# Two-layer conditioned transformer trunk with convolution, attention and feed-forward branches

A Trainium2 kernel in Tile, and a series of changes to it. Each change is traced through the code, then its result is given.

The kernel keeps 256 latent and 256 context tokens in SBUF as eight `x` tiles of 128 channels and runs two layers over them. PE forms most products from high and low F32R parts with `mm3`, ACT and DVE evacuate PSUM and do most of the elementwise work, and SP streams the weight units into the "raw" slots, from which ACT and DVE fill "whi" and "wlo". PSUM is divided into four "main" banks, two "sc" banks, one "pt" bank and one "po" bank. Generators such as the attention's `run` and the conditioning sums are advanced by `slot()` between and inside the matmul groups. Tile derives the semaphores from reads and writes, while `tc.issue_after` and the `queue` list add issue order where the code asks for it.

## The inputs

The reference program's inputs, by name, type and shape:

~~~text
x: float32 [1, 256, 1024]
c: float32 [1, 1024]
ctx: float32 [1, 256, 1024]
c_ctx: float32 [1024]
w_ada: float32 [2, 1024, 6144]
b_ada: float32 [2, 6144]
norm1_g: float32 [2, 1024]
w_in: float32 [2, 1024, 4608]
conv_dw: float32 [2, 31, 512]
conv_dw_b: float32 [2, 512]
conv_ln_g: float32 [2, 512]
conv_ln_b: float32 [2, 512]
w_conv_out: float32 [2, 512, 1024]
na_rpb: float32 [2, 8, 15, 31]
w_na_out: float32 [2, 512, 1024]
w_out: float32 [2, 1024, 1024]
norm2_g: float32 [2, 1024]
w_up: float32 [2, 1024, 5632]
ffn_dw: float32 [2, 3, 5632]
ffn_dw_b: float32 [2, 5632]
w_down: float32 [2, 2816, 1024]
final_norm_g: float32 [1024]
~~~

## The kernel

This version passes the check below. Parts that the changes do not touch are left out, as marked.

~~~python
from contextlib import ExitStack
import concourse.bass as bass
import concourse.tile as tile
from concourse import mybir
from concourse._compat import with_exitstack
from concourse.masks import make_identity
F32 = mybir.dt.float32
F32R = mybir.dt.float32r
BF16 = mybir.dt.bfloat16
AF = mybir.ActivationFunctionType
ALU = mybir.AluOpType
AX = mybir.AxisListType
P = 128
D = 1024
KD = D // P
DEPTH = 2
S = 256
GW = 64
HEADS = 8
HD = 64
CONV = 512
KC = CONV // P
TAPS = 31
PAD = TAPS // 2
FFN = 2816
KF = FFN // P
EPS = 1e-6
MASKED = -1.0e30
UW = 1024
LAT, CTX = slice(0, S), slice(S, 2 * S)
BADA, N1G, DW, DWB, LNG, LNB, N2G, FDW, FDB, NPAR = 0, 48, 56, 180, 184, 188, 192, 200, 332, 376
U_GLU0, U_V, U_IN, U_NA, U_CO, U_WO, U_UP, U_DN = 0, 2, 6, 36, 40, 44, 52, 96
NU = 118
T_GLU, T_Q, T_K, T_GATE = 0, 6, 10, 14
SWAP16 = [(i + 16) % 32 for i in range(32)]
@with_exitstack
def trunk(ctx: ExitStack, tc: tile.TileContext, xt, cvec, crow, wall, wada, params, bias_t, rope_t, out):
    nc = tc.nc
    pe, act, dve, pool, sp = nc.tensor, nc.scalar, nc.vector, nc.gpsimd, nc.sync
    PS = bass.MemoryType.PSUM
    cp = ctx.enter_context(tc.tile_pool(name="const", bufs=1))
    xp = ctx.enter_context(tc.tile_pool(name="x", bufs=1))
    wp = ctx.enter_context(tc.tile_pool(name="w", bufs=1))
    hp = ctx.enter_context(tc.tile_pool(name="h", bufs=1))
    tp = ctx.enter_context(tc.tile_pool(name="tmp", bufs=1))
    psp = ctx.enter_context(tc.tile_pool(name="ps", bufs=1, space=PS))
    uid = [0]
    def nm(s):
        uid[0] += 1
        return f"{s}_{uid[0]}"
    BANKS = {"main": 4, "sc": 2, "pt": 1, "po": 1}
    def psum(tag="main"):
        return psp.tile([P, 512], F32, tag=tag, bufs=BANKS[tag], name=nm(tag))
    def tmp(w=512):
        return tp.tile([P, w], F32, tag="t", bufs=5, name=nm("t"))
    def small(shape, tag, bufs=2):
        return tp.tile(shape, F32, tag=tag, bufs=bufs, name=nm(tag))
    def sl(w, i):
        return w[:, i * P : (i + 1) * P]
    side = []
    def add_side(gen):
        side.append(gen)
    def slot():
        for g in list(side):
            try:
                next(g)
            except StopIteration:
                side.remove(g)
    def whole(g):
        while True:
            try:
                next(g)
            except StopIteration as e:
                return e.value
    def finish(g):
        for _ in g:
            pass
        if g in side:
            side.remove(g)
    start = ExitStack()
    ea0 = start.enter_context(tc.tile_pool(name="ea0", bufs=1))
    cv = cp.tile([P, KD, 2], F32, name="cv")
    act.dma_start(cv, cvec)
    par = cp.tile([P, DEPTH * NPAR + KD], F32, name="par")
    act.dma_start(par[:, :DW], params[:, :DW])
    ident = cp.tile([P, P], F32, name="ident")
    make_identity(nc, ident)
    one = cp.tile([P, 1], F32, name="one")
    dve.memset(one, 1.0)
    act.activation(small([P, 1], "wb", 4), one, AF.Silu)
    mhalf = cp.tile([P, 4], F32, name="mhalf")
    dve.memset(mhalf, -0.5)
    sil = ea0.tile([P, 2 * KD + 32], F32, name="sil")
    dve.memset(sil, 0.0)
    act.activation(sil[:, : 2 * KD], cv.rearrange("p k s -> p (k s)"), AF.Silu)
    warm = psum("sc")
    def busy(n):
        for _ in range(n):
            mm = pe.matmul(sl(warm, 0), ident, ident, start=True, stop=True)
        return mm
    queue = [busy(14)]
    def queued(f, *a):
        with tc.issue_after(queue[-1].ins):
            queue.append(f(*a))
    def pr(l, off, n):
        return par[:, l * NPAR + off : l * NPAR + off + n]
    lastdma = [None]
    def raw_unit(src, r=None):
        r = wp.tile([P, UW], F32, tag="raw", bufs=4, name=nm("raw")) if r is None else r
        lastdma[0] = sp.dma_start(r, src)
        return r
    def wparts(l, u, at=None, cuts=2):
        r = wp.tile([P, UW], F32, tag="raw", bufs=4, name=nm("raw"))
        hi = (at or wp).tile([P, UW], F32R, tag="whi", bufs=4, name=nm("whi"))
        lo = (at or wp).tile([P, UW], F32R, tag="wlo", bufs=4, name=nm("wlo"))
# ... lines 116 to 118 left out
        def split(c):
            act.copy(hi[:, c], r[:, c])
            dve.tensor_tensor(lo[:, c], r[:, c], hi[:, c].bitcast(F32), ALU.subtract)
        def more():
            for c in cs[1:]:
                split(c)
        split(cs[0])
        return (hi, lo), more
    def wunit(l, u, at=None, cuts=1):
        w, more = wparts(l, u, at, cuts)
        more()
        return w
    def cols(w, i):
        return sl(w[0], i), sl(w[1], i)
    def mm3(ps, w, xh, xl, start, stop):
        pe.matmul(ps, w[0], xh, start=start, stop=False)
        pe.matmul(ps, w[0], xl, start=False, stop=False)
        pe.matmul(ps, w[1], xh, start=False, stop=stop)
    def group(ps, ws, xh, xl, c):
        n = len(ws)
        for k in range(n):
            mm3(ps[:, c], ws[k], xh[k][:, c], xl[k][:, c], k == 0, k == n - 1)
            if k == n // 2 - 1 and c.stop - c.start > S:
                slot()
        slot()
        return ps
    def unit8(l, u, at=None):
        w = wunit(l, u, at)
        return [cols(w, i) for i in range(KD)]
    mods = [cp.tile([P, 6 * KD, 2], F32, name=f"mod{l}") for l in range(DEPTH)]
    def ada_half(ps, u, r):
        for g in range(4):
            mm = pe.matmul(
                ps[32 * g : 32 * g + 32, :S], sil[:, 8 * u + 2 * g : 8 * u + 2 * g + 32], r[:, g * S : (g + 1) * S],
                start=u == 0, stop=u == 1,
            )
        return mm
    def ada_products(l, j, bank, place=lambda: None):
        ps = psum(bank)
        for u in range(2):
            ada_half(ps, u, raw_unit(wada[l, 2 * j + u], place()))
        return ps
    lastev = [None]
    def ada_rows(ps):
        ev = tmp()[:, :S]
        lastev[0] = act.copy(ev, ps[:, :S])
        return ev
    def ada_sums(l, j, ev):
        n = slice(j, j + 9, 8) if l == 0 and j < 8 else slice(2 * j, 2 * j + 2)
        pt = psum("pt")
        for i in range(2):
            mm = pe.transpose(sl(pt, i), sl(ev, i), ident)
        m = mods[l][:, n, :]
        dve.tensor_reduce(m, pt[:, :S].rearrange("p (i g s) -> p i s g", i=2, g=4)[:, :, 0:2, :], AX.X, ALU.add)
        b = par[:, l * NPAR + BADA : l * NPAR + BADA + 6 * KD][:, n].unsqueeze(2).to_broadcast([P, 2, 2])
        dve.tensor_tensor(m, m, b, ALU.add)
        return mm
    def ada_all(chunks, rest=0):
        for l, j in chunks:
            ev = ada_rows(ada_products(l, j, "sc"))
            yield
            yield
            ada_sums(l, j, ev)
            for _ in range(rest):
                yield
    def across(pool_, s, **kw):
        t = pool_.tile([P, D], F32, name=nm("sb"), **kw)
        sp.dma_start(t, crow[s].partition_broadcast(P))
        with tc.issue_after(lastev[0].ins):
            act.activation(t, t, AF.Silu)
        return t
    pace = [1.0]
    def ada_dots(l, tiles, sb, place=lambda: None):
        left = 0
        for n in tiles:
            while left < len(sb):
                yield
                left += pace[0]
            left -= len(sb)
            r = raw_unit(wada[l, n], place())
            for s, v in enumerate(sb):
                dve.tensor_tensor_reduce(
                    tmp().bitcast(BF16), r, v, 1.0, pr(l, BADA + n, 1), ALU.mult, ALU.add, mods[l][:, n, s : s + 1]
                )
    def ada_now(j, place):
        ev = ada_rows(ada_products(0, j, "po", place))
        yield
        ada_sums(0, j, ev)
        gain(0, 1, N1G, j)
    def mod2(l, part, k):
        return mods[l][:, part * KD + k, :]
    def mod(l, part, k, s):
        return mod2(l, part, k)[:, s : s + 1]
    gains = {}
    def gain(l, part, off, k, ns=2):
        if (l, part) not in gains:
            gains[l, part] = cp.tile([P, KD, 2], F32, name=f"gain{l}_{part}")
        a = gains[l, part][:, k, :ns]
        g = pr(l, off + k, 1).to_broadcast([P, ns])
        dve.scalar_tensor_tensor(a, mod2(l, part, k)[:, :ns], 1.0, g, ALU.add, ALU.mult)
    x = [xp.tile([P, 2 * S], F32, name=f"x{k}") for k in range(KD)]
    class SumSq:
        def __init__(self, T, at, apart):
            self.T, self.n, self.apart = T, 0, apart
            self.acc = at
            self.parts = [self.acc]
        def add(self, src, last=False):
            T = self.T
# ... lines 227 to 240 left out
    def sum_squares(n, T, apart=False):
        at = tp.tile([P, 512], F32, tag="ss", name=nm("ss"))
        return [SumSq(T, at[:, i * T : (i + 1) * T], apart) for i in range(n)]
    def rstd(ss, n, bank):
        nt = ss.T // P
        pt = psum("pt")
        for i, p in enumerate(ss.parts):
            for t in range(nt):
                pe.matmul(
                    pt[:, t : t + 1], sl(p, t), one, start=i == 0 and t == 0, stop=i == len(ss.parts) - 1,
                    skip_group_check=True,
                )
        return (yield from root(pt, nt, n, bank))
    def root(pt, nt, n, bank):
        red = small([P, nt], "red")
        mid = dve.tensor_scalar(red, pt[:, :nt], 1.0 / n, EPS, ALU.mult, ALU.add)
        rs = small([P, nt], "rs")
        pool.tensor_tensor(rs, red, mhalf[:, :nt], ALU.pow)
        yield mid
        yield
        pb = psum(bank)
        for t in range(nt):
            pe.transpose(sl(pb, t), rs[:, t : t + 1].to_broadcast([P, P]), ident)
        return pb
    def h_tiles():
        return [[hp.tile([P, 2 * S + 2], F32R, tag=f"h{i}{k}", name=nm("h")) for k in range(KD)] for i in range(2)]
    def modulated(l, pb, scale, shift, k, h, streams):
        hi, lo = h[0][k], h[1][k]
        y = tmp()
        for s in streams:
            c = slice(s * S, (s + 1) * S)
            o = (s - streams[0]) * S
            a, b = gains[l, scale][:, k, s : s + 1], mod(l, shift, k, s)
            dve.scalar_tensor_tensor(y[:, c], x[k][:, c], a, pb[:, o : o + S], ALU.mult, ALU.mult)
            high = act.activation(hi[:, c], y[:, c], AF.Identity, bias=b)
            low = dve.scalar_tensor_tensor(lo[:, c], y[:, c], b, hi[:, c].bitcast(F32), ALU.add, ALU.subtract)
        return high, low
    def norm(l, acc, scale, shift, goff, h, streams, rest=0):
        for _ in range(rest):
            yield
        pb = yield from rstd(acc, D, "po")
        for k in range(KD):
            if streams[0] == 0:
                gain(l, scale, goff, k, 1 if l == DEPTH - 1 and scale == 4 else 2)
        for k in range(KD):
            modulated(l, pb, scale, shift, k, h, streams)
            if k % 2:
                yield
    HALF = [slice(0, HD), slice(HD, P)]
    class Attention:
        def __init__(self, l, eb, T, V, oh, ol):
            self.l, self.eb, self.T, self.V, self.oh, self.ol = l, eb, T, V, oh, ol
            self.todo, self.soft, self.pv, self.n, self.at = [], [], [], 0, 0
            self.ctx, self.pairs, self.last = [], 0, None
        def pair(self, j, q, k, bt, last):
            self.pairs, self.last = self.pairs + 1, last
            self.todo.append((self.n, LAT, [(j, qt, q, k, bt) for qt in range(2)]))
            if self.T > S:
                self.ctx.append((j, None, q, k, None))
                if len(self.ctx) == 2:
                    self.todo.append((self.n, CTX, self.ctx))
                    self.ctx = []
        def busy(self):
            return self.todo or self.soft or self.pv
        def ahead(self, j):
            while any(it[0] <= j for _, _, its in self.todo for it in its):
                self.step(True)
        def run(self):
            while True:
                self.step()
                yield
        def step(self, now=False):
            self.n += 1
            since = self.n - self.at
            if not now and (since < (4 if self.todo else 3 if self.soft else 2) or not self.todo and self.pairs < 4):
                return
            if self.todo and not now and self.n - self.todo[0][0] < 2:
                return
            self.at = self.n
            pv, self.pv = self.pv, []
            soft, self.soft = self.soft, []
            for what, its, pps in soft:
                with tc.issue_after(self.last.ins), tc.issue_after(self.done.ins):
                    self.turn(what, its, pps)
            for work in pv:
                self.values(*work, "sc" if work[0] == CTX and not (soft or self.todo) else "po")
            if self.todo:
                _, what, its = self.todo.pop(0)
                outs = [self.products(it, [psum(t) for t in tags]) for it, tags in zip(its, (("sc", "sc"), ("pt", "main")))]
                self.soft.append((what, its, [(self.scores if what == LAT else self.ctx_scores)(it, o) for it, o in zip(its, outs)]))
        def product(self, out, q, k, c, d):
            for n, (a, b) in enumerate(((0, 0), (0, 1), (1, 0))):
                for o, r in zip(out, HALF):
                    pe.matmul(o, q[r, a, c], k[r, b, d], start=n == 0, stop=n == 2)
        def products(self, it, out):
            j, qt, q, k, bt = it
            if qt is not None:
                self.product(out, q, k, slice(qt * P, (qt + 1) * P), slice(0, 2 * S))
            else:
                for t in range(2):
                    self.product([ps[:, t * S : (t + 1) * S] for ps in out], q, k, slice(S + t * P, S + (t + 1) * P), CTX)
            return out
        def scores(self, it, out):
            qt, bt = it[1], it[-1]
            pps = []
            for i, ps in enumerate(out):
                mx = small([P, 1], "mx")
                p2, b2 = ps.rearrange("p (a k) -> p a k", a=2), bt[:, 2 * qt + i :: 4 - 2 * qt - i, :]
                dve.tensor_tensor_reduce(p2, p2, b2, -1.0, 3.0e38, ALU.add, ALU.min, mx)
                pp = self.eb.tile([P, 512], F32, tag="pp", bufs=4, name=nm("pp"))
# ... lines 351 to 357 left out
        def ctx_scores(self, it, out):
            pps = []
            for ps in out:
                mx = small([P, 2], "mx2")
                dve.tensor_reduce(mx, ps.rearrange("p (q k) -> p q k", q=2), AX.X, ALU.max, negate=True)
                pp = self.eb.tile([P, 512], F32, tag="pp", bufs=4, name=nm("pp"))
                sm = small([P, 2], "sm2")
                for t in range(2):
                    c = slice(t * S, (t + 1) * S)
                    self.exp = act.activation(pp[:, c], ps[:, c], AF.Exp, bias=mx[:, t : t + 1], accum_out=sm[:, t : t + 1])
                ri = small([P, 2], "ri2")
                dve.reciprocal(ri, sm)
                for t in range(2):
                    c = slice(t * S, (t + 1) * S)
                    self.done = act.mul(pp[:, c], pp[:, c], ri[:, t : t + 1])
                pps.append(pp)
            return pps
        def turn(self, what, its, pps):
            pts = [self.eb.tile([P, 4, S], F32, tag="pT", bufs=4, name=nm("pT")) for _ in range(2)]
            for n, tags in enumerate((("sc", "sc"), ("pt", "main"))):
                for i, pp in enumerate(pps[n]):
                    pt = psum(tags[i])
                    if what == LAT:
                        for kt in range(4):
                            pe.transpose(sl(pt, kt), sl(pp, kt), ident)
                        act.copy(pts[i][:, :, n * P : (n + 1) * P], pt.rearrange("p (k q) -> p k q", k=4))
                    else:
                        for t in range(2):
                            for kt in range(2):
                                pe.transpose(pt[:, kt * S + t * P : kt * S + (t + 1) * P], sl(pp, 2 * t + kt), ident)
                        act.copy(pts[i][:, 2 * n : 2 * n + 2, :], pt.rearrange("p (k q) -> p k q", k=2))
            js = [its[0][0]] if what == LAT else [it[0] for it in its]
            self.pv.append((what, js, pts))
        def values(self, what, js, pts, bank):
            po = psum(bank)
            kts = range(4) if what == LAT else range(2, 4)
            for n, j in enumerate(js):
                c = slice(n * S, (n + 1) * S)
                for kt in kts:
                    for i in range(2):
                        h = 2 * j + i
                        pe.matmul(
                            po[i * HD : (i + 1) * HD, c], self.V[kt][:, h * HD : (h + 1) * HD],
                            pts[i][:, 2 * n + kt - kts[0], :], start=kt == kts[0], stop=kt == kts[-1],
                        )
            for n, j in enumerate(js):
                c = slice(n * S, (n + 1) * S)
                act.copy(self.oh[j][:, what], po[:, c])
                dve.tensor_tensor(self.ol[j][:, what], po[:, c], self.oh[j][:, what].bitcast(F32), ALU.subtract)
    sums0 = psum("pt")
    def sum0(q, first, last):
        for t in range(4):
            mm = pe.matmul(sums0[:, t : t + 1], sl(q, t), one, start=first and t == 0, stop=last, skip_group_check=True)
        return mm
    ada0 = psum("po")
    for k in range(KD):
        sp.dma_start(x[k], xt[k])
        q = tmp()
        if k < KD - 1:
            act.activation(q, x[k], AF.Square)
        else:
            act.activation(q[:, LAT], x[k][:, LAT], AF.Square)
            dve.tensor_tensor(q[:, CTX], x[k][:, CTX], x[k][:, CTX], ALU.mult)
        if k >= KD - 2:
            queued(sum0, q, False, k == KD - 1)
        elif k % 2:
            dve.tensor_tensor(q, q, prev, ALU.add)
            queued(sum0, q, k == 1, False)
            queued(busy, 3)
        prev = q
        if k >= KD - 3 and k != KD - 2:
            ra = raw_unit(wada[0, k // (KD - 1)])
            if k < KD - 1:
                queued(ada_half, ada0, 0, ra)
    queued(ada_half, ada0, 1, ra)
    h1 = h_tiles()
    for l in range(DEPTH):
        last = l == DEPTH - 1
        NS = 1 if last else 2
        T = NS * S
        ALL = slice(0, T)
        with ExitStack() if last else start as e1a:
            ea = e1a.enter_context(tc.tile_pool(name=f"ea{l}", bufs=1)) if last else ea0
            cb = [ea.tile([P, NS, S], F32, name=f"cb{l}_{j}") for j in range(KC)]
            oh = [ea.tile([P, T], F32R, name=f"oh{l}_{j}") for j in range(4)]
            ol = [ea.tile([P, T], F32R, name=f"ol{l}_{j}") for j in range(4)]
            rope = ea.tile([P, 2, S], F32, name=f"rope{l}")
            NU_ = KC if last else 2
            us = [ea.tile([P, NS, S + 2 * PAD], F32, name=f"u{l}_{i}") for i in range(NU_)]
# ... lines 447 to 449 left out
            def new_gate(pool_, n):
                g = pool_.tile([P, T], F32, name=f"g{l}_{n}")
                gates.append(g)
                return g
            taps = []
            def conv_tap(j, t):
                w = par[:, l * NPAR + DW + j * TAPS + t : l * NPAR + DW + j * TAPS + t + 1]
                src = us[j % NU_][:, :, t : t + S]
                if t == 0:
                    dve.tensor_scalar(cb[j], src, w, pr(l, DWB + j, 1), ALU.mult, ALU.add)
                else:
                    dve.scalar_tensor_tensor(cb[j], src, w, cb[j], ALU.mult, ALU.add)
            rate = [0]
            def conv_run():
                while True:
                    for _ in range(rate[0]):
                        if taps:
                            conv_tap(*taps.pop(0))
                    yield
            def glu(j, pa, pg):
                while taps and taps[0][0] <= j - NU_:
                    conv_tap(*taps.pop(0))
                sg = tmp()
                act.activation(sg[:, :T], pg[:, :T], AF.Sigmoid)
                dve.tensor_tensor(
                    us[j % NU_][:, :, PAD : PAD + S],
                    pa[:, :T].rearrange("p (s t) -> p s t", s=NS),
                    sg[:, :T].rearrange("p (s t) -> p s t", s=NS), ALU.mult,
                )
                taps.extend((j, t) for t in range(TAPS))
            def in_group(t, c, tag="main"):
                return group(psum(tag), unit8(l, U_IN + t), *h1, c)
            def glu_groups(j):
                pa = in_group(T_GLU + 2 * (j - 1), ALL)
                pg = in_group(T_GLU + 2 * (j - 1) + 1, ALL)
                glu(j, pa, pg)
            raw_gates = []
            def gate(pool_, n, raw=True):
                ps = in_group(T_GATE + n, ALL)
                g = new_gate(pool_, n)
                if raw:
                    act.copy(g, ps[:, :T])
                    raw_gates.append(g)
                else:
                    act.activation(g, ps[:, :T], AF.Sigmoid)
            with ExitStack() as e1b:
                eb = e1b.enter_context(tc.tile_pool(name=f"eb{l}", bufs=1))
                V = [eb.tile([P, CONV], F32, name=f"V{l}_{t}") for t in range(4)]
                att = Attention(l, eb, T, V, oh, ol)
                def v_tile(pv, w, k, toks, parts=range(3)):
                    i = k % 2
                    for t in toks:
                        c = slice(t * P, (t + 1) * P)
                        b = slice(i * 512, (i + 1) * 512)
                        for n in parts:
                            pe.matmul(
                                pv[t], h1[n == 1][k][:, c], w[n == 2][:, b], start=k + n == 0, stop=k == KD - 1 and n == 2
                            )
                if l == 0:
                    pv = [psum() for _ in range(4)]
                    places = [0]
                    def place():
                        places[0] += 1
                        if places[0] % 2:
                            return eb.tile([P, UW], F32, tag="q", bufs=2, name=nm("raw"))
                        return eb.tile([P, UW], F32, tag="k", bufs=2, name=nm("raw"))
                    sums = root(sums0, 4, D, "po")
                    next(sums)
                    ev = ada_rows(ada0)
                    rv = wp.tile([P, UW], F32, tag="raw", bufs=4, name=nm("raw"))
                    wv = [wp.tile([P, UW], F32R, tag=t, bufs=4, name=nm(t)) for t in ("whi", "wlo")]
                    cuts = [slice(i * 512, (i + 1) * 512) for i in range(2)]
                    for c in cuts:
                        sp.dma_start(rv[:, c], wall[l, U_V][:, c])
                    rg = raw_unit(wall[l, U_GLU0])
                    wg = [wp.tile([P, UW], F32R, tag=t, bufs=4, name=nm(t)) for t in ("whi", "wlo")]
                    with tc.issue_after(lastev[0].ins):
                        act.copy(wv[0][:, cuts[0]], rv[:, cuts[0]])
                    def low_part(w, r, c):
                        dve.tensor_tensor(w[1][:, c], r[:, c], w[0][:, c].bitcast(F32), ALU.subtract)
                    def more():
                        act.copy(wg[0][:, cuts[0]], rg[:, cuts[0]])
                        act.copy(pb, ps)
                        act.copy(wv[0][:, cuts[1]], rv[:, cuts[1]])
                        act.copy(wg[0][:, cuts[1]], rg[:, cuts[1]])
                        for w, r, c in ((wv, rv, cuts[0]), (wg, rg, cuts[0]), (wv, rv, cuts[1])):
                            low_part(w, r, c)
                    queued(busy, 2)
                    queued(ada_sums, 0, 0, ev)
                    gain(0, 1, N1G, 0)
                    with tc.issue_after(queue[-1].ins):
                        ps = whole(sums)
                        queue.append(busy(6))
                    pb = tp.tile([P, 512], F32, tag="ss", name="rstd0")
                    pg0 = [psum("sc") for _ in range(2)]
                    wgs = {0: wg}
                    parts0 = [(k, i) for k in range(KD) for i in range(2)]
                    def glu0(n):
                        for _ in range(n):
                            k, i = parts0.pop(0)
                            if k == 4 and i == 0:
                                with tc.issue_after(low[0].ins), tc.issue_after(low[1].ins):
                                    wgs[1] = wunit(l, U_GLU0 + 1)
                            wg = wgs[k // 4]
                            mm3(pg0[i], cols(wg, 4 * i + k % 4), h1[0][k][:, ALL], h1[1][k][:, ALL], k == 0, k == KD - 1)
                    for k in range(KD):
                        if k % 2 == 0 and k:
                            with tc.issue_after(low[0].ins), tc.issue_after(low[1].ins):
                                wv = wunit(l, U_V + k // 2, cuts=2)
                        low = modulated(0, ps if k == 0 else pb, 1, 0, k, h1, (0, 1))
                        if k == 0:
                            with tc.issue_after(low[0].ins), tc.issue_after(low[1].ins):
                                more()
                            with tc.issue_after(queue[-1].ins):
                                v_tile(pv, wv, k, range(4), parts=(0,))
                            v_tile(pv, wv, k, range(4), parts=(1,))
                        elif k == 1:
                            with tc.issue_after(low[1].ins):
                                low_part(wg, rg, cuts[1])
                        if k == 5:
                            with tc.issue_after(lastdma[0].ins):
                                sp.dma_start(par[:, DW:], params[:, DW:])
                                sp.dma_start(rope, rope_t)
                        if k + 1 < KD:
                            nxt = ada_now(k + 1, place)
                            next(nxt)
                        v_tile(pv, wv, k, range(4), parts=range(3) if k else (2,))
                        if k + 1 < KD:
                            finish(nxt)
                        glu0(2 if k else 1)
                    glu0(1)
                    glu(0, *pg0)
                else:
                    sp.dma_start(rope, rope_t)
                    pg0 = [psum("sc") for _ in range(2)]
                    for uu in range(2):
                        wg = wunit(l, U_GLU0 + uu)
                        for i in range(2):
                            for kk in range(4):
                                k = 4 * uu + kk
                                mm3(pg0[i][:, ALL], cols(wg, 4 * i + kk), h1[0][k][:, ALL], h1[1][k][:, ALL], k == 0, k == KD - 1)
                            slot()
                    glu(0, *pg0)
# ... lines 593 to 596 left out
                def qk(j):
                    att.ahead(j - 2)
                    bt = eb.tile([P, 5, S], F32, tag="bias", bufs=2 if last else 1, name=nm("bias"))
                    both = []
                    for what in range(2):
# ... lines 602 to 612 left out
                        f = eb.tile([P, 2, w], F32R, tag="qk"[what], bufs=2, name=nm("qk"))
# ... lines 614 to 660 left out
            with ExitStack() as e1c:
                ec = e1c.enter_context(tc.tile_pool(name=f"ec{l}", bufs=1))
                if l == 0:
                    sb0 = [across(ec, s) for s in range(2)]
                    def ada_more():
                        yield from ada_all([(0, 8)])
                        yield from ada_dots(0, range(26, 40), sb0)
# ... lines 668 to 670 left out
                sh_ = [ec.tile([P, T], F32R, name=f"sh{l}_{j}") for j in range(KC)]
                sl_ = [ec.tile([P, T], F32R, name=f"sl{l}_{j}") for j in range(KC)]
                def layer_norm():
# ... lines 674 to 680 left out
                    sm = tp.tile([P, 512], F32, tag="ss", name=nm("ss"))
# ... lines 682 to 713 left out
                def branch(base, xh, xl):
                    for n in range(0, KD, 2):
                        w = wunit(l, base + n // 2)
                        for i in range(2):
                            yield n + i, group(psum(), [cols(w, 4 * i + k) for k in range(KC)], xh, xl, ALL)
# ... lines 719 to 728 left out
                def residual(ss_, ps, part, n, s, off):
                    c = slice(s * S, (s + 1) * S)
                    dve.scalar_tensor_tensor(x[n][:, c], ps[:, off : off + S], mod(l, part, n, s), x[n][:, c], ALU.mult, ALU.add)
                    ss_.add(x[n][:, c], n == KD - 1)
                h2 = z
                RAW = slice(S, 2 * S + 2)
                def plain(k):
                    hi, lo = z[0][k][:, CTX], z[1][k][:, CTX]
                    g = gains[l, 4][:, k, 0:1]
                    lastev[0] = act.activation(hi, x[k][:, LAT], AF.Identity, scale=g)
                    dve.scalar_tensor_tensor(lo, x[k][:, LAT], g, hi.bitcast(F32), ALU.mult, ALU.subtract)
                def plain_shift(k):
                    hi, lo = (z[i][k][:, 2 * S : 2 * S + 2] for i in range(2))
                    b = mod(l, 3, k, 0).to_broadcast([P, 2])
                    act.copy(hi, b)
                    dve.tensor_tensor(lo, b, hi.bitcast(F32), ALU.subtract)
# ... lines 745 to 751 left out
                NB = KD if last else KD // 2
# ... lines 753 to 775 left out
        with ExitStack() as e2:
            ef = e2.enter_context(tc.tile_pool(name=f"ef{l}", bufs=1))
# ... lines 778 to 783 left out
            def ffn_conv(ps, t):
                c = tmp()[:, :T].rearrange("p (s t) -> p s t", s=NS)
                pv_ = ps[:, :T].rearrange("p (s t) -> p s t", s=NS)
                w = [pr(l, FDW + 3 * t + i, 1) for i in range(3)]
                act.activation(c, pv_, AF.Identity, bias=pr(l, FDB + t, 1), scale=w[1])
                dve.scalar_tensor_tensor(
                    c[:, :, 1:], pv_[:, :, : S - 1], w[0], c[:, :, 1:], ALU.mult, ALU.add
                )
                dve.scalar_tensor_tensor(
                    c[:, :, : S - 1], pv_[:, :, 1:], w[2], c[:, :, : S - 1], ALU.mult, ALU.add
                )
                return c
            fh, fl = {}, {}
            def ffn_out(i, pa, pg):
                cg = ffn_conv(pg, KF + i)
                act.activation(cg, cg, AF.Silu)
                ca = ffn_conv(pa, i)
                cg_, ca_ = (c.rearrange("p s t -> p (s t)") for c in (cg, ca))
                dve.tensor_tensor(ca_, ca_, cg_, ALU.mult)
                if not last and i == KF - 1:
                    while not both:
                        next(ad)
                if i < KF - 1 or last:
                    a = ef.tile([P, T], F32R, name=f"fh{l}_{i}")
                    b = ef.tile([P, T], F32R, name=f"fl{l}_{i}")
                else:
                    ab = ef.tile([P, 2 * T], F32R, tag="late", name=f"fhl{l}_{i}")
                    a, b = ab[:, :T], ab[:, T:]
                lastev[0] = act.copy(a, ca_)
                dve.tensor_tensor(b, ca_, a.bitcast(F32), ALU.subtract)
                fh[i], fl[i] = a, b
            ups = [U_UP + t for i in range(KF) for t in (i, KF + i)]
            first = [unit8(l, u, ef if last else None) for u in ups[:4]]
            pss = [psum("sc"), psum("sc"), psum(), psum()]
            if last:
                with tc.issue_after(lastev[0].ins):
                    act.activation(small([P, 1], "mx"), one, AF.Silu)
                for k in range(KD):
                    for w, ps in zip(first, pss):
                        mm3(ps[:, : S + 2], w[k], h2[0][k][:, RAW], h2[1][k][:, RAW], k == 0, k == KD - 1)
                    if k == 2:
                        next(sums)
                    if k == 4:
                        pb = whole(sums)
                for k in range(KD):
                    modulated(l, pb, 4, 3, k, h2, (0,))
                rb = ef.tile([P, 512], F32, name="rstd1")
                act.copy(rb[:, LAT], pb[:, LAT])
                for i, ps in enumerate(pss):
                    b = small([P, 1], "wb", 4)
                    act.copy(b, ps[:, S : S + 1])
                    u = ef.tile([P, S], F32, name=f"u{l}_{i}")
                    dve.tensor_tensor(u, ps[:, LAT], rb[:, LAT], ALU.mult)
                    act.activation(u, u, AF.Identity, bias=b)
                    pss[i] = u
            else:
                for k in range(KD):
                    for w, ps in zip(first, pss):
                        mm3(ps[:, LAT], w[k], h2[0][k][:, LAT], h2[1][k][:, LAT], k == 0, k == KD - 1)
                    slot()
# ... lines 844 to 851 left out
            if not last:
                sb = [across(ef, 0), across(ef, 1, tag="late")]
                both = []
                def ada_later():
                    yield from ada_dots(0, range(40, 48), sb)
                    yield from ada_dots(1, range(0, 16), sb)
                    both.append(True)
                    yield from ada_dots(1, range(16, 40), sb[:1])
                ad = ada_later()
                add_side(ad)
                pace[0] = 0.7
            for i in range(2, KF):
                w = [unit8(l, ups[2 * i + t]) for t in range(2)]
                pa, pg = (group(psum(), w_, *h2, ALL) for w_ in w)
                ffn_out(i, pa, pg)
                if last and i in (3, 4):
                    ffn_out(i - 3, pss[2 * i - 6], pss[2 * i - 5])
            if not last:
                h1 = h_tiles()
            if last:
                eps = small([P, 1], "wb", 4)
                dve.memset(eps, EPS)
            sss = sum_squares(NS, S, last)
            NB = 0 if last else KD - 2
            if not last:
                pace[0] = 0.55
            else:
                pace[0] = 0.3
                row = lambda: ef.tile([P, UW], F32, tag="row", bufs=2, name=nm("row"))
                add_side(ada_dots(1, range(40, 48), [across(ef, 0)], row))
            for streams, ns in [((0, 1), range(NB)), *(((s,), range(NB, KD)) for s in range(NS))]:
                wu = None
                c = slice(streams[0] * S, (streams[-1] + 1) * S)
                for n in ns:
                    ps = psum()
                    for k in range(KF):
                        t = n * KF + k
                        if t % 8 == 0 or not wu:
                            wu = wunit(l, U_DN + t // 8)
                        mm3(ps[:, c], cols(wu, t % 8), fh[k][:, c], fl[k][:, c], k == 0, k == KF - 1)
                        if k % 4 == 3:
                            slot()
                    for s in streams:
                        residual(sss[s], ps, 5, n, s, s * S)
                    if last:
                        scaled = act.mul(x[n][:, CTX], x[n][:, LAT], par[:, DEPTH * NPAR + n : DEPTH * NPAR + n + 1])
                        if n == KD - 2:
                            with tc.issue_after(scaled.ins):
                                act.activation(small([P, 1], "wb", 4), one, AF.Sqrt)
                if not last and streams == (0,):
                    finish(ad)
                if not last and len(streams) == 1:
                    nl = norm(1, sss[streams[0]], 1, 0, N1G, h1, streams, streams[0])
                    add_side(nl)
            if last:
                std, rs = small([P, 2], "red"), small([P, 2], "rs")
                pt = psum("pt")
                for i, p in enumerate(sss[0].parts):
                    for t in range(2):
                        pe.matmul(
                            pt[:, t : t + 1], sl(p, t), one, start=i == 0 and t == 0, stop=i == len(sss[0].parts) - 1,
                            skip_group_check=True,
                        )
                act.activation(std, pt[:, 0:2], AF.Sqrt, bias=eps, scale=1.0 / D)
                dve.reciprocal(rs, std)
                pb = psum("po")
                for t in range(2):
                    pe.transpose(sl(pb, t), rs[:, t : t + 1].to_broadcast([P, P]), ident)
                for k in range(0, KD, 2):
                    y = tmp()
# ... lines 922 to 928 left out
def _tiles(w):
    import numpy as np
    k, n = w.shape
    return np.ascontiguousarray(w.reshape(k // P, P, n // P, P).transpose(2, 1, 0, 3)).reshape(n // P, P, k)
def _units(w_in, w_conv_out, w_na_out, w_out, w_up, w_down):
    import numpy as np
    t_in = _tiles(w_in)
    glu0 = [np.concatenate([t_in[0][:, h], t_in[4][:, h]], axis=1) for h in (slice(0, 512), slice(512, 1024))]
    v = w_in[:, 2048:2560].reshape(4, 2, P, 512).transpose(0, 2, 1, 3).reshape(4, P, UW)
    glu = [t_in[i] for j in range(1, 4) for i in (j, 4 + j)]
    branch = [np.concatenate(list(_tiles(w)[i : i + 2]), axis=1) for w in (w_na_out, w_conv_out) for i in range(0, 8, 2)]
    down = _tiles(w_down).reshape(8, P, KF, P).transpose(0, 2, 1, 3).reshape(22, 8, P, P)
    down = down.transpose(0, 2, 1, 3).reshape(22, P, UW)
    return np.stack([*glu0, *v, *glu, *t_in[8:16], *t_in[20:36], *branch, *_tiles(w_out), *_tiles(w_up), *down])
def _ada_units(w):
    import numpy as np
    u = np.ascontiguousarray(w.transpose(0, 2, 1)).reshape(DEPTH, 48, P, UW).copy()
    u[0, :16] = w[0][:, : 2 * D].reshape(2, 4, P, 2, 8, P).transpose(4, 0, 2, 1, 3, 5).reshape(16, P, UW)
    u[0, 16:26] = w[0].reshape(2, 4, P, 24, S).transpose(3, 0, 2, 1, 4)[8:13].reshape(10, P, UW)
    return u
def _rope_tables():
    import numpy as np
    half = HD // 2
    inv = (np.float32(10000.0) ** (-np.arange(0, half, 2, dtype=np.float32) / np.float32(half))).astype(np.float32)
    t = np.arange(S)
    pos = np.stack([(t // GW), (t % GW)]).astype(np.float32)
    d = np.arange(P) % HD
    ang = pos[d // half] * inv[d % 16][:, None]
    cos, sin = np.cos(ang.astype(np.float64)), np.sin(ang.astype(np.float64))
    sin = np.where((d % half < 16)[:, None], -sin, sin)
    return np.stack([cos, sin], axis=1).astype(np.float32)
# ... lines 960 to 972 left out
def kernel(**inputs):
# ... lines 974 to 978 left out
    def chan(v):
        return v.reshape(-1, P).T
# ... lines 981 to 1005 left out
    args = [
        nc.dram_tensor(f"in_{n}", v.shape, mybir.dt.from_np(v.dtype), kind="ExternalInput").ap()
        for n, v in arrays.items()
    ]
    out = nc.dram_tensor("out_0", (KD // 2, P, 2 * S), F32, kind="ExternalOutput").ap()
# ... lines 1011 to 1016 left out
~~~

## The check

Each version is built for the chip and then run in the instruction-level simulator with its race detector on. The run must end, and the outputs must be finite and agree with the reference within bounds. A version can fail by a data race (a PSUM bank conflict among them), a semaphore race, a deadlock, NaN or inf, wrong values, a read of memory that it has not written, or a refusal by the build. The simulator fills memory that was never written with NaN and refuses most reads of bytes that still belong to an earlier tile. Tile gives a tile its slot at its first write; tiles of one tag take their slots in the order in which the code first writes them, while other ready work may be reordered; a deadlock over slots is found when the kernel is built.

## Change 1, to the kernel above

~~~diff
--- before.py
+++ after.py
@@ -406,10 +406,11 @@
                 dve.tensor_tensor(self.ol[j][:, what], po[:, c], self.oh[j][:, what].bitcast(F32), ALU.subtract)
     sums0 = psum("pt")
     def sum0(q, first, last):
-        for t in range(4):
-            mm = pe.matmul(sums0[:, t : t + 1], sl(q, t), one, start=first and t == 0, stop=last, skip_group_check=True)
+        for t in (2, 3, 0, 1):
+            mm = pe.matmul(sl(sums0, t), sl(q, t), one.to_broadcast([P, P]), start=first and t == 2, stop=last, skip_group_check=True)
         return mm
     ada0 = psum("po")
+    ra = []
     for k in range(KD):
         sp.dma_start(x[k], xt[k])
         q = tmp()
~~~

The change has sum0 write each token block's sum across its own 128 columns of sums0, in the order 2, 3, 0, 1 with the start flag on block 2, and sets ra to an empty list before the loop. Two things are to be checked: whether the four columns of sums0 that root reads hold the four blocks' sums, and whether the single start flag precedes every other write to that bank.

`sum0` multiplies `sl(q, t)`, the squares of 128 tokens, by `one.to_broadcast([P, P])`. Every output column is therefore the same vector of per-token sums, and it fills `sl(sums0, t)`. Block 0 occupies columns 0 to 127, and blocks 1, 2 and 3 begin at columns 128, 256 and 384. The reader is `root(sums0, 4, D, "po")`, which takes `pt[:, :nt]`, columns 0 to 3. All four columns belong to block 0, so `rs` holds four copies of the first 128 latent tokens' factors. The transposes into `sl(pb, t)` then spread that one block over all four token blocks.

The start flag is raised where `first and t == 2`, the first product of the call at k = 1. It clears the bank's written-bits. Blocks 3, 0 and 1 of that call overwrite, and later calls, chained by `queued`, add. `ra = []` is rebound at k = 5 before its first use.

The accumulation is right, yet 384 of the 512 tokens are normalised with another token's factor.

Verdict: it gives wrong values.

Result: the version gave wrong values.

~~~text
output 0 (1, 256, 1024): relative error 5.569e-01 (under 2e-2 is asked for); farthest at (0, 60, 366): 12.044281959533691 for -1.9737181663513184
~~~

## Change 2, to the kernel above

~~~diff
--- before.py
+++ after.py
@@ -375,17 +375,17 @@
         def turn(self, what, its, pps):
             pts = [self.eb.tile([P, 4, S], F32, tag="pT", bufs=4, name=nm("pT")) for _ in range(2)]
             for n, tags in enumerate((("sc", "sc"), ("pt", "main"))):
-                for i, pp in enumerate(pps[n]):
-                    pt = psum(tags[i])
+                outs = [psum(t) for t in tags]
+                for src in range(4):
+                    o = src * P if what == LAT else src % 2 * S + src // 2 * P
+                    for halves in (HALF, HALF[::-1]):
+                        for pt, pp, r in zip(outs, pps[n], halves):
+                            pe.transpose(pt[:, o + r.start : o + r.stop], sl(pp, src)[r], ident[r, r])
+                for pt, pT in zip(outs, pts):
                     if what == LAT:
-                        for kt in range(4):
-                            pe.transpose(sl(pt, kt), sl(pp, kt), ident)
-                        act.copy(pts[i][:, :, n * P : (n + 1) * P], pt.rearrange("p (k q) -> p k q", k=4))
+                        act.copy(pT[:, :, n * P : (n + 1) * P], pt.rearrange("p (k q) -> p k q", k=4))
                     else:
-                        for t in range(2):
-                            for kt in range(2):
-                                pe.transpose(pt[:, kt * S + t * P : kt * S + (t + 1) * P], sl(pp, 2 * t + kt), ident)
-                        act.copy(pts[i][:, 2 * n : 2 * n + 2, :], pt.rearrange("p (k q) -> p k q", k=2))
+                        act.copy(pT[:, 2 * n : 2 * n + 2, :], pt.rearrange("p (k q) -> p k q", k=2))
             js = [its[0][0]] if what == LAT else [it[0] for it in its]
             self.pv.append((what, js, pts))
         def values(self, what, js, pts, bank):
~~~

The change splits each transpose in turn into two 64-partition halves, alternates them between two banks opened together, and copies both banks out afterwards. Two things are to be checked: whether transposes from different row halves that may run at once never write the same bank of outs, and whether offset o puts every source block where the copies into pT expect it for both LAT and CTX.

Inside one `src`, the pass over `HALF` sends rows 0 to 63 to `outs[0]` and rows 64 to 127 to `outs[1]`. The pass over `HALF[::-1]` sends rows 64 to 127 to `outs[0]` and rows 0 to 63 to `outs[1]`. Both operands, `sl(pp, src)[r]` and `ident[r, r]`, sit on 64 partitions, so the halves are different row tiles of the PE array. Each product writes 64 columns on all 128 partitions. At `src` = 0 the first "sc" bank thus receives columns 0 to 63 from one row tile and columns 64 to 127 from the other, two instructions later. The only reader, `act.copy`, comes after all sixteen products, so no wait stands between those two writes. The Trainium skill's page "PSUM — Partial Sum Buffer" says that writes from different row tiles into one bank and quadrant collide; disjoint columns do not help.

The offset is right. LAT uses `src * P`. CTX has `src` = 2t + kt and gives kt·256 + t·128, the column the copies expect.

The fault is the unordered pair of writes to the first "sc" bank, which harms a chip too.

Verdict: it fails with a data race.

Result: the version failed with a data race.

~~~text
PsumBankConflict: PSUM bank conflict (core 0): PE WRITE(sc_169_1016) and the earlier PE WRITE(sc_169_1016) both use PSUM bank 0, partitions 0-31, and nothing orders them: the earlier instruction is PE instruction #460 and engine PE is only synchronized with PE instructions through #386. PSUM collision: two Tensor Engine matmuls from different row tiles (stationary operands at SBUF partitions 0 and 64, tiling mode 64x128) write the same PSUM bank quadrant (partitions 0-127 and 0-127) without ordering. The PE array runs different row tiles of one tiling mode concurrently; on trn2 this is NRT error 1004 (PSUM_COLLISION) at 4 or more fp32 columns per matmul and silently wrong sums at 1-2 columns. Order the two with a semaphore wait, or put them on different banks. (neuron-cc's scheduler fences such pairs, in a pass concourse does not run; Tile serializes the accesses to each PSUM bank.)
[cut]
~~~

## Change 3, to the kernel above

~~~diff
--- before.py
+++ after.py
@@ -373,22 +373,23 @@
                 pps.append(pp)
             return pps
         def turn(self, what, its, pps):
-            pts = [self.eb.tile([P, 4, S], F32, tag="pT", bufs=4, name=nm("pT")) for _ in range(2)]
+            pT = self.eb.tile([P, 2, 4, S], F32, tag="pT", bufs=2, name=nm("pT"))
             for n, tags in enumerate((("sc", "sc"), ("pt", "main"))):
+                outs = [psum(t).rearrange("p (i s q) -> p i s q", i=2, s=4) for t in tags]
                 for i, pp in enumerate(pps[n]):
-                    pt = psum(tags[i])
+                    for s in range(4):
+                        src = s if what == LAT else s % 2 * 2 + s // 2
+                        for pt, r in zip(outs, HALF):
+                            pe.transpose(pt[:, i, s], sl(pp, src)[r], ident[r, r])
+                for pt, r in zip(outs, HALF):
                     if what == LAT:
-                        for kt in range(4):
-                            pe.transpose(sl(pt, kt), sl(pp, kt), ident)
-                        act.copy(pts[i][:, :, n * P : (n + 1) * P], pt.rearrange("p (k q) -> p k q", k=4))
+                        act.copy(pT[:, :, :, n * P + r.start : n * P + r.stop], pt)
                     else:
-                        for t in range(2):
-                            for kt in range(2):
-                                pe.transpose(pt[:, kt * S + t * P : kt * S + (t + 1) * P], sl(pp, 2 * t + kt), ident)
-                        act.copy(pts[i][:, 2 * n : 2 * n + 2, :], pt.rearrange("p (k q) -> p k q", k=2))
+                        to = pT[:, :, 2 * n : 2 * n + 2].rearrange("p i k (t q) -> p i (k t) q", t=2)
+                        act.copy(to[:, :, :, r], pt)
             js = [its[0][0]] if what == LAT else [it[0] for it in its]
-            self.pv.append((what, js, pts))
-        def values(self, what, js, pts, bank):
+            self.pv.append((what, js, pT))
+        def values(self, what, js, pT, bank):
             po = psum(bank)
             kts = range(4) if what == LAT else range(2, 4)
             for n, j in enumerate(js):
@@ -398,7 +399,7 @@
                         h = 2 * j + i
                         pe.matmul(
                             po[i * HD : (i + 1) * HD, c], self.V[kt][:, h * HD : (h + 1) * HD],
-                            pts[i][:, 2 * n + kt - kts[0], :], start=kt == kts[0], stop=kt == kts[-1],
+                            pT[:, i, 2 * n + kt - kts[0]], start=kt == kts[0], stop=kt == kts[-1],
                         )
             for n, j in enumerate(js):
                 c = slice(n * S, (n + 1) * S)
~~~

The change transposes probabilities in 64-partition halves, gives each half its own bank for both heads, and gathers both heads in one pT tile with two slots. Two things are to be checked: whether row halves that may run at once never write the same bank, and whether src and the rearranged view to place every key block and query half in pT where values reads it.

`zip(outs, HALF)` ties `outs[0]` to rows 0 to 63 and `outs[1]` to rows 64 to 127, for both heads `i` and all four `s`. For n = 0 these are the two "sc" banks, for n = 1 "pt" and "main". Each tile of `outs` therefore sees one row tile during its whole life, and the next tile in its bank waits for the `act.copy` that reads it. Row halves that run at once always write different banks.

Each bank is viewed as 2 × 4 × 64 columns. For LAT, slot `s` is key block `s`, and the copy puts it at query n·128 + `r.start`. For CTX, `src` runs 0, 2, 1, 3, so `s` = 2·kt + t. The view `to` merges `(k t)` in that same order, and its last axis is cut by `r`. `values` reads `pT[:, i, 2 * n + kt - kts[0]]`, which is key block kt for LAT and block kt − 2 of item n for CTX.

One `pT` is written per `turn` and read by `values` in the following active step, after that step's `turn`. Two are live at once, and `bufs=2` provides two.

Verdict: it passes the check.

Result: the version passed the check.

## Change 4, to the kernel above

This one passes the check and is taken as given; a later change starts from it.

~~~diff
--- before.py
+++ after.py
@@ -90,6 +90,8 @@
     act.activation(small([P, 1], "wb", 4), one, AF.Silu)
     mhalf = cp.tile([P, 4], F32, name="mhalf")
     dve.memset(mhalf, -0.5)
+    eps = cp.tile([P, 1], F32, name="eps")
+    dve.memset(eps, EPS)
     sil = ea0.tile([P, 2 * KD + 32], F32, name="sil")
     dve.memset(sil, 0.0)
     act.activation(sil[:, : 2 * KD], cv.rearrange("p k s -> p (k s)"), AF.Silu)
@@ -98,7 +100,7 @@
         for _ in range(n):
             mm = pe.matmul(sl(warm, 0), ident, ident, start=True, stop=True)
         return mm
-    queue = [busy(14)]
+    queue = [busy(11)]
     def queued(f, *a):
         with tc.issue_after(queue[-1].ins):
             queue.append(f(*a))
@@ -153,10 +155,12 @@
                 start=u == 0, stop=u == 1,
             )
         return mm
-    def ada_products(l, j, bank, place=lambda: None):
+    def ada_products(l, j, bank, place=lambda: None, after=None):
         ps = psum(bank)
         for u in range(2):
-            ada_half(ps, u, raw_unit(wada[l, 2 * j + u], place()))
+            r = raw_unit(wada[l, 2 * j + u], place())
+            with tc.issue_after(after.ins) if after else ExitStack():
+                ada_half(ps, u, r)
         return ps
     lastev = [None]
     def ada_rows(ps):
~~~

## Change 5, on top of change 4

This one passes the check and is taken as given; some later changes start from it.

~~~diff
--- before.py
+++ after.py
@@ -173,7 +173,13 @@
         for i in range(2):
             mm = pe.transpose(sl(pt, i), sl(ev, i), ident)
         m = mods[l][:, n, :]
+        if (l, j) == (0, 0):
+            g, first = pr(0, N1G, 1), small([P, 1], "wb", 4)
+            dve.scalar_tensor_tensor(first, pr(0, BADA + KD, 1), 1.0, g, ALU.add, ALU.mult)
         dve.tensor_reduce(m, pt[:, :S].rearrange("p (i g s) -> p i s g", i=2, g=4)[:, :, 0:2, :], AX.X, ALU.add)
+        if (l, j) == (0, 0):
+            gains[0, 1] = cp.tile([P, KD, 2], F32, name="gain0_1")
+            dve.scalar_tensor_tensor(gains[0, 1][:, 0, :], mod2(0, 1, 0), g, first.to_broadcast([P, 2]), ALU.mult, ALU.add)
         b = par[:, l * NPAR + BADA : l * NPAR + BADA + 6 * KD][:, n].unsqueeze(2).to_broadcast([P, 2, 2])
         dve.tensor_tensor(m, m, b, ALU.add)
         return mm
@@ -204,8 +210,8 @@
                 dve.tensor_tensor_reduce(
                     tmp().bitcast(BF16), r, v, 1.0, pr(l, BADA + n, 1), ALU.mult, ALU.add, mods[l][:, n, s : s + 1]
                 )
-    def ada_now(j, place):
-        ev = ada_rows(ada_products(0, j, "po", place))
+    def ada_now(j, place, after):
+        ev = ada_rows(ada_products(0, j, "po", place, after))
         yield
         ada_sums(0, j, ev)
         gain(0, 1, N1G, j)
@@ -410,10 +416,11 @@
                 dve.tensor_tensor(self.ol[j][:, what], po[:, c], self.oh[j][:, what].bitcast(F32), ALU.subtract)
     sums0 = psum("pt")
     def sum0(q, first, last):
-        for t in range(4):
-            mm = pe.matmul(sums0[:, t : t + 1], sl(q, t), one, start=first and t == 0, stop=last, skip_group_check=True)
+        for t in (2, 3, 0, 1):
+            mm = pe.matmul(sl(sums0, t), sl(q, t), one.to_broadcast([P, P]), start=first and t == 2, stop=last, skip_group_check=True)
         return mm
     ada0 = psum("po")
+    ra = []
     for k in range(KD):
         sp.dma_start(x[k], xt[k])
         q = tmp()
@@ -517,7 +524,7 @@
                         if places[0] % 2:
                             return eb.tile([P, UW], F32, tag="q", bufs=2, name=nm("raw"))
                         return eb.tile([P, UW], F32, tag="k", bufs=2, name=nm("raw"))
-                    sums = root(sums0, 4, D, "po")
+                    sums = root(sums0.rearrange("p (t q) -> p t q", t=4)[:, :, 0], 4, D, "po")
                     next(sums)
                     ev = ada_rows(ada0)
                     rv = wp.tile([P, UW], F32, tag="raw", bufs=4, name=nm("raw"))
@@ -540,10 +547,9 @@
                             low_part(w, r, c)
                     queued(busy, 2)
                     queued(ada_sums, 0, 0, ev)
-                    gain(0, 1, N1G, 0)
                     with tc.issue_after(queue[-1].ins):
                         ps = whole(sums)
-                        queue.append(busy(6))
+                        queue.append(busy(5))
                     pb = tp.tile([P, 512], F32, tag="ss", name="rstd0")
                     pg0 = [psum("sc") for _ in range(2)]
                     wgs = {0: wg}
@@ -566,7 +572,7 @@
                                 more()
                             with tc.issue_after(queue[-1].ins):
                                 v_tile(pv, wv, k, range(4), parts=(0,))
-                            v_tile(pv, wv, k, range(4), parts=(1,))
+                            vmm = v_tile(pv, wv, k, range(4), parts=(1,))
                         elif k == 1:
                             with tc.issue_after(low[1].ins):
                                 low_part(wg, rg, cuts[1])
@@ -575,7 +581,7 @@
                                 sp.dma_start(par[:, DW:], params[:, DW:])
                                 sp.dma_start(rope, rope_t)
                         if k + 1 < KD:
-                            nxt = ada_now(k + 1, place)
+                            nxt = ada_now(k + 1, place, None if k else vmm)
                             next(nxt)
                         v_tile(pv, wv, k, range(4), parts=range(3) if k else (2,))
                         if k + 1 < KD:
@@ -825,9 +831,9 @@
                 for k in range(KD):
                     for w, ps in zip(first, pss):
                         mm3(ps[:, : S + 2], w[k], h2[0][k][:, RAW], h2[1][k][:, RAW], k == 0, k == KD - 1)
-                    if k == 2:
+                    if k == 4:
                         next(sums)
-                    if k == 4:
+                    if k == 6:
                         pb = whole(sums)
                 for k in range(KD):
                     modulated(l, pb, 4, 3, k, h2, (0,))
@@ -872,9 +878,6 @@
                     ffn_out(i - 3, pss[2 * i - 6], pss[2 * i - 5])
             if not last:
                 h1 = h_tiles()
-            if last:
-                eps = small([P, 1], "wb", 4)
-                dve.memset(eps, EPS)
             sss = sum_squares(NS, S, last)
             NB = 0 if last else KD - 2
             if not last:
@@ -905,7 +908,7 @@
                 if not last and streams == (0,):
                     finish(ad)
                 if not last and len(streams) == 1:
-                    nl = norm(1, sss[streams[0]], 1, 0, N1G, h1, streams, streams[0])
+                    nl = norm(1, sss[streams[0]], 1, 0, N1G, h1, streams, 3 * streams[0])
                     add_side(nl)
             if last:
                 std, rs = small([P, 2], "red"), small([P, 2], "rs")
~~~

## Change 6, on top of change 5

~~~diff
--- before.py
+++ after.py
@@ -424,23 +424,27 @@
     for k in range(KD):
         sp.dma_start(x[k], xt[k])
         q = tmp()
-        if k < KD - 1:
-            act.activation(q, x[k], AF.Square)
-        else:
+        if k == KD - 1:
             act.activation(q[:, LAT], x[k][:, LAT], AF.Square)
             dve.tensor_tensor(q[:, CTX], x[k][:, CTX], x[k][:, CTX], ALU.mult)
-        if k >= KD - 2:
-            queued(sum0, q, False, k == KD - 1)
+            for c in (CTX, LAT):
+                dve.tensor_tensor(q[:, c], q[:, c], prev[:, c], ALU.add)
         elif k % 2:
+            dve.tensor_tensor(q, x[k], x[k], ALU.mult)
             dve.tensor_tensor(q, q, prev, ALU.add)
-            queued(sum0, q, k == 1, False)
-            queued(busy, 3)
+        else:
+            act.activation(q, x[k], AF.Square)
+        if k % 2:
+            if k == KD - 1:
+                queued(ada_half, ada0, 0, ra[0])
+                queued(busy, 2)
+            queued(sum0, q, k == 1, k == KD - 1)
+            if k == 1:
+                queued(busy, 2)
         prev = q
-        if k >= KD - 3 and k != KD - 2:
-            ra = raw_unit(wada[0, k // (KD - 1)])
-            if k < KD - 1:
-                queued(ada_half, ada0, 0, ra)
-    queued(ada_half, ada0, 1, ra)
+        if k in (KD - 3, KD - 1):
+            ra.append(raw_unit(wada[0, k // (KD - 1)]))
+    queued(ada_half, ada0, 1, ra[1])
     h1 = h_tiles()
     for l in range(DEPTH):
         last = l == DEPTH - 1
@@ -513,9 +517,10 @@
                         c = slice(t * P, (t + 1) * P)
                         b = slice(i * 512, (i + 1) * 512)
                         for n in parts:
-                            pe.matmul(
+                            mm = pe.matmul(
                                 pv[t], h1[n == 1][k][:, c], w[n == 2][:, b], start=k + n == 0, stop=k == KD - 1 and n == 2
                             )
+                    return mm
                 if l == 0:
                     pv = [psum() for _ in range(4)]
                     places = [0]
@@ -878,6 +883,9 @@
                     ffn_out(i - 3, pss[2 * i - 6], pss[2 * i - 5])
             if not last:
                 h1 = h_tiles()
+            if last:
+                eps = small([P, 1], "wb", 4)
+                dve.memset(eps, EPS)
             sss = sum_squares(NS, S, last)
             NB = 0 if last else KD - 2
             if not last:
@@ -908,7 +916,7 @@
                 if not last and streams == (0,):
                     finish(ad)
                 if not last and len(streams) == 1:
-                    nl = norm(1, sss[streams[0]], 1, 0, N1G, h1, streams, 3 * streams[0])
+                    nl = norm(1, sss[streams[0]], 1, 0, N1G, h1, streams, streams[0])
                     add_side(nl)
             if last:
                 std, rs = small([P, 2], "red"), small([P, 2], "rs")
~~~

The change sums squares in pairs before sum0, keeps the ada tiles in the list ra, returns the last matmul from v_tile, and restores the late eps and the former norm delay. Two things are to be checked: whether the four sum0 calls cover all eight squares exactly once, and whether holding ada_half behind vmm leaves an order in which every "po" bank is released.

Even k squares `x[k]` on ACT into `q`, and `prev = q` hands that tile to the next trip. Odd k forms its own square, adds `prev`, and alone reaches `sum0`. The last trip adds the CTX and LAT halves separately, which together cover all 512 columns. The calls at k = 1, 3, 5 and 7 hold the pairs (0,1), (2,3), (4,5) and (6,7), so each square enters once. The start flag comes with k = 1 and the stop with k = 7. `ra[0]` is appended at k = 5 and used at k = 7, and `ra[1]` is used after the loop.

"po" has one bank. `ada0` is read by `ada_rows`, then `root` writes the factors. These are read by the first `modulated` and by `act.copy(pb, ps)`. `vmm`, the last product of `parts=(1,)`, needs that `modulated` and the `wv` copy, and nothing from the next "po" tile. `ada_half` for block 1 follows `vmm`, and its `act.copy` frees the bank. No wait points backwards.

The late `eps` takes a "wb" slot whose earlier tiles have all had their readers issued, and it is set before the Sqrt.

Verdict: it passes the check.

Result: the version passed the check.

## Change 7, on top of change 5

~~~diff
--- before.py
+++ after.py
@@ -424,23 +424,27 @@
     for k in range(KD):
         sp.dma_start(x[k], xt[k])
         q = tmp()
-        if k < KD - 1:
-            act.activation(q, x[k], AF.Square)
-        else:
+        if k == KD - 1:
             act.activation(q[:, LAT], x[k][:, LAT], AF.Square)
             dve.tensor_tensor(q[:, CTX], x[k][:, CTX], x[k][:, CTX], ALU.mult)
-        if k >= KD - 2:
-            queued(sum0, q, False, k == KD - 1)
+            for c in (CTX, LAT):
+                dve.tensor_tensor(q[:, c], q[:, c], prev[:, c], ALU.add)
         elif k % 2:
+            dve.tensor_tensor(q, x[k], x[k], ALU.mult)
             dve.tensor_tensor(q, q, prev, ALU.add)
-            queued(sum0, q, k == 1, False)
-            queued(busy, 3)
+        else:
+            act.activation(q, x[k], AF.Square)
+        if k % 2:
+            if k == KD - 1:
+                queued(ada_half, ada0, 0, ra[0])
+                queued(busy, 2)
+            queued(sum0, q, k == 1, k == KD - 1)
+            if k == 1:
+                queued(busy, 2)
         prev = q
-        if k >= KD - 3 and k != KD - 2:
-            ra = raw_unit(wada[0, k // (KD - 1)])
-            if k < KD - 1:
-                queued(ada_half, ada0, 0, ra)
-    queued(ada_half, ada0, 1, ra)
+        if k in (KD - 3, KD - 1):
+            ra.append(raw_unit(wada[0, k // (KD - 1)]))
+    queued(ada_half, ada0, 1, ra[1])
     h1 = h_tiles()
     for l in range(DEPTH):
         last = l == DEPTH - 1
@@ -513,9 +517,10 @@
                         c = slice(t * P, (t + 1) * P)
                         b = slice(i * 512, (i + 1) * 512)
                         for n in parts:
-                            pe.matmul(
+                            mm = pe.matmul(
                                 pv[t], h1[n == 1][k][:, c], w[n == 2][:, b], start=k + n == 0, stop=k == KD - 1 and n == 2
                             )
+                    return mm
                 if l == 0:
                     pv = [psum() for _ in range(4)]
                     places = [0]
@@ -524,7 +529,7 @@
                         if places[0] % 2:
                             return eb.tile([P, UW], F32, tag="q", bufs=2, name=nm("raw"))
                         return eb.tile([P, UW], F32, tag="k", bufs=2, name=nm("raw"))
-                    sums = root(sums0.rearrange("p (t q) -> p t q", t=4)[:, :, 0], 4, D, "po")
+                    sums = root(sums0, 4, D, "po")
                     next(sums)
                     ev = ada_rows(ada0)
                     rv = wp.tile([P, UW], F32, tag="raw", bufs=4, name=nm("raw"))
@@ -547,9 +552,10 @@
                             low_part(w, r, c)
                     queued(busy, 2)
                     queued(ada_sums, 0, 0, ev)
+                    gain(0, 1, N1G, 0)
                     with tc.issue_after(queue[-1].ins):
                         ps = whole(sums)
-                        queue.append(busy(5))
+                        queue.append(busy(6))
                     pb = tp.tile([P, 512], F32, tag="ss", name="rstd0")
                     pg0 = [psum("sc") for _ in range(2)]
                     wgs = {0: wg}
~~~

The change sums squares in pairs before sum0, keeps the ada tiles in ra, returns a matmul from v_tile, passes sums0 itself to root, and calls gain for block 0 again. Two things are to be checked: whether the first four columns of sums0 hold the sums of the four token blocks, and whether the repeated gain leaves gains[0, 1] correct for modulated.

`sum0` in the version it starts from writes `sl(sums0, t)` from `one.to_broadcast([P, P])`, so block t's sums are repeated over columns 128·t to 128·t + 127. The pairing before it is sound: the four calls at k = 1, 3, 5 and 7 contain all eight squares once. The reader, however, is now `root(sums0, 4, D, "po")`, whose `pt[:, :nt]` is columns 0 to 3. These are four copies of block 0, while blocks 1, 2 and 3 stand at columns 128, 256 and 384, which nothing reads. `rs[:, t : t + 1]` is the same vector for every t, and `pb` gives tokens 128 to 511 the factors of tokens 0 to 127.

The repeated `gain(0, 1, N1G, 0)` finds `gains[0, 1]` already made. It runs after `ada_sums` has added the bias to `mods[0]`, and it writes (mod + 1)·g, the value already there, so `modulated` gets the right gain.

The normalised `h1` is wrong for 384 of 512 tokens, and attention carries that into the output.

Verdict: it gives wrong values.

Result: the version gave wrong values.

~~~text
output 0 (1, 256, 1024): relative error 5.569e-01 (under 2e-2 is asked for); farthest at (0, 60, 366): 12.044273376464844 for -1.9737181663513184
~~~

## Change 8, to the kernel above

~~~diff
--- before.py
+++ after.py
@@ -319,14 +319,14 @@
             self.at = self.n
             pv, self.pv = self.pv, []
             soft, self.soft = self.soft, []
+            for work in pv:
+                self.values(*work, "sc" if work[0] == CTX and not (soft or self.todo) else "po")
             for what, its, pps in soft:
                 with tc.issue_after(self.last.ins), tc.issue_after(self.done.ins):
                     self.turn(what, its, pps)
-            for work in pv:
-                self.values(*work, "sc" if work[0] == CTX and not (soft or self.todo) else "po")
             if self.todo:
                 _, what, its = self.todo.pop(0)
-                outs = [self.products(it, [psum(t) for t in tags]) for it, tags in zip(its, (("sc", "sc"), ("pt", "main")))]
+                outs = [self.products(it, [psum(t) for t in tags]) for it, tags in zip(its, (("main", "main"), ("sc", "sc")))]
                 self.soft.append((what, its, [(self.scores if what == LAT else self.ctx_scores)(it, o) for it, o in zip(its, outs)]))
         def product(self, out, q, k, c, d):
             for n, (a, b) in enumerate(((0, 0), (0, 1), (1, 0))):
@@ -375,17 +375,17 @@
         def turn(self, what, its, pps):
             pts = [self.eb.tile([P, 4, S], F32, tag="pT", bufs=4, name=nm("pT")) for _ in range(2)]
             for n, tags in enumerate((("sc", "sc"), ("pt", "main"))):
-                for i, pp in enumerate(pps[n]):
-                    pt = psum(tags[i])
+                outs = [psum(t) for t in tags]
+                for src in range(4):
+                    o = src * P if what == LAT else src % 2 * S + src // 2 * P
+                    for halves in (HALF, HALF[::-1]):
+                        for pt, pp, r in zip(outs, pps[n], halves):
+                            pe.transpose(pt[:, o + r.start : o + r.stop], sl(pp, src)[r], ident[r, r])
+                for pt, pT in zip(outs, pts):
                     if what == LAT:
-                        for kt in range(4):
-                            pe.transpose(sl(pt, kt), sl(pp, kt), ident)
-                        act.copy(pts[i][:, :, n * P : (n + 1) * P], pt.rearrange("p (k q) -> p k q", k=4))
+                        act.copy(pT[:, :, n * P : (n + 1) * P], pt.rearrange("p (k q) -> p k q", k=4))
                     else:
-                        for t in range(2):
-                            for kt in range(2):
-                                pe.transpose(pt[:, kt * S + t * P : kt * S + (t + 1) * P], sl(pp, 2 * t + kt), ident)
-                        act.copy(pts[i][:, 2 * n : 2 * n + 2, :], pt.rearrange("p (k q) -> p k q", k=2))
+                        act.copy(pT[:, 2 * n : 2 * n + 2, :], pt.rearrange("p (k q) -> p k q", k=2))
             js = [its[0][0]] if what == LAT else [it[0] for it in its]
             self.pv.append((what, js, pts))
         def values(self, what, js, pts, bank):
~~~

The change runs values before turn, moves the score products to "main" and "sc" banks, and splits turn's transposes into alternating 64-partition halves. Two things are to be checked: whether the "main" and "sc" slots can always be released in first-write order when step runs inside an open group, and whether transposes from different row halves that may run at once never write the same bank.

In the new `step`, `values` writes one "po" tile, or an "sc" tile only when `soft` and `self.todo` are both empty. `turn` writes "sc", "sc", "pt", "main", and `products` writes "main", "main", "sc", "sc". ACT or DVE instructions of the same step read each of them. `product` alternates between its two outputs, so it needs two free "main" slots of four. In `glu_groups`, `pa` and the open `pg` hold two. The other two suffice, because `turn`'s "main" tile is freed by its own `act.copy`. No circle closes there.

`turn` sends rows 0 to 63 to `outs[0]` under `HALF`, then rows 64 to 127 to the same `outs[0]` under `HALF[::-1]`. For n = 0 that is an "sc" bank, written on all 128 partitions at columns 0 to 63 and 64 to 127. The copies come only after every product of that `n`, so no wait separates the two.

By the Trainium skill's page "TensorE: Matmul & The Clock Gate", products in different row groups run concurrently. Issue order therefore does not keep the writes apart, and they race on one bank, on a chip as well.

Verdict: it fails with a data race.

Result: the version failed with a data race.

~~~text
PsumBankConflict: PSUM bank conflict (core 0): PE WRITE(sc_169_1016) and the earlier PE WRITE(sc_169_1016) both use PSUM bank 0, partitions 0-31, and nothing orders them: the earlier instruction is PE instruction #460 and engine PE is only synchronized with PE instructions through #387. PSUM collision: two Tensor Engine matmuls from different row tiles (stationary operands at SBUF partitions 0 and 64, tiling mode 64x128) write the same PSUM bank quadrant (partitions 0-127 and 0-127) without ordering. The PE array runs different row tiles of one tiling mode concurrently; on trn2 this is NRT error 1004 (PSUM_COLLISION) at 4 or more fp32 columns per matmul and silently wrong sums at 1-2 columns. Order the two with a semaphore wait, or put them on different banks. (neuron-cc's scheduler fences such pairs, in a pass concourse does not run; Tile serializes the accesses to each PSUM bank.)
[cut]
~~~
